# A change to a kernel

A Trainium2 kernel in Tile for eight cores. Each change is traced through the code before it is run; then its result is given, and at the end why.

## The inputs

From the reference program:

~~~python
D_MODEL = 1024
BATCH = 1
SEQ = 256
DEPTH = 2
DEC_BATCH = 1
DEC_SEQ = 512
PAST_LEN = 128
HEAD_DIM = 64
GRID_W = 64
NA_HEADS = 8
NA_WIN_ROWS = 8
NA_WIN_COLS = 16
NA_QCOLS = 16
NA_KCOLS = 32
GQA_Q_HEADS = 8
GQA_KV_HEADS = 2
AXIAL_THETA = 10000.0
DIFF_HEADS = 8
D_FF = 4 * D_MODEL
ROPE_THETA = 10000.0
Q_BLOCK = 128
NORM_EPS = 1e-6
QK_NORM_EPS = 1e-6
SUBLN_EPS = 1e-5
A_WIDTH = NA_HEADS * HEAD_DIM
B_Q_WIDTH = GQA_Q_HEADS * HEAD_DIM
B_KV_WIDTH = GQA_KV_HEADS * HEAD_DIM
EVEN_IN = 3 * A_WIDTH + B_Q_WIDTH + 2 * B_KV_WIDTH
EVEN_OUT = A_WIDTH + B_Q_WIDTH
EVEN_SPLITS = [A_WIDTH, 2 * A_WIDTH, 3 * A_WIDTH, 3 * A_WIDTH + B_Q_WIDTH,
               3 * A_WIDTH + B_Q_WIDTH + B_KV_WIDTH]
DIFF_WIDTH = 2 * DIFF_HEADS * HEAD_DIM
ODD_IN = 3 * DIFF_WIDTH
ODD_SPLITS = [DIFF_WIDTH, 2 * DIFF_WIDTH]
N_EVEN = (DEPTH + 1) // 2
N_ODD = DEPTH // 2
kernel_name = "hybrid_natten_gqa_diffattn_encoder"
_drawn_inputs = setup_float32
def setup_float32(seed: int = 0) -> dict:
    key = jax.random.key(0)
    ks = jax.random.split(key, 24)
    f32 = jnp.float32
    def normal(k, shape, scale):
        return jax.random.normal(k, shape, dtype=f32) * scale
    def gain(k, shape):
        return 1.0 + 0.02 * jax.random.normal(k, shape, dtype=f32)
    return {
        "x_prompt": normal(ks[0], (BATCH, SEQ, D_MODEL), 1.0),
        "x_sample": normal(ks[1], (DEC_BATCH, DEC_SEQ, D_MODEL), 1.0),
        "ln_mix_e": gain(ks[2], (N_EVEN, D_MODEL)),
        "w_in_e": normal(ks[3], (N_EVEN, D_MODEL, EVEN_IN), D_MODEL ** -0.5),
        "rpb": normal(ks[4], (N_EVEN, NA_HEADS, 2 * NA_WIN_ROWS - 1, 2 * NA_WIN_COLS - 1), 0.02),
        "q_norm_b": gain(ks[5], (N_EVEN, HEAD_DIM)),
        "k_norm_b": gain(ks[6], (N_EVEN, HEAD_DIM)),
        "w_out_e": normal(ks[7], (N_EVEN, EVEN_OUT, D_MODEL), EVEN_OUT ** -0.5),
        "ln_mix_o": gain(ks[8], (N_ODD, D_MODEL)),
        "w_in_o": normal(ks[9], (N_ODD, D_MODEL, ODD_IN), D_MODEL ** -0.5),
        "lambda_q1": normal(ks[10], (N_ODD, HEAD_DIM), 0.1),
        "lambda_k1": normal(ks[11], (N_ODD, HEAD_DIM), 0.1),
        "lambda_q2": normal(ks[12], (N_ODD, HEAD_DIM), 0.1),
        "lambda_k2": normal(ks[13], (N_ODD, HEAD_DIM), 0.1),
        "subln_g": gain(ks[14], (N_ODD, 2 * HEAD_DIM)),
        "w_out_o": normal(ks[15], (N_ODD, DIFF_WIDTH, D_MODEL), DIFF_WIDTH ** -0.5),
        "ln_mlp": gain(ks[16], (DEPTH, D_MODEL)),
        "w_up": normal(ks[17], (DEPTH, D_MODEL, D_FF), D_MODEL ** -0.5),
        "w_down": normal(ks[18], (DEPTH, D_FF, D_MODEL), D_FF ** -0.5),
        "ln_f": gain(ks[19], (D_MODEL,)),
    }
def setup_float32(seed=0):
    import zlib
    import numpy as np
    out = dict(_drawn_inputs(seed))
    spreads = {}
    factors = {'ln_mix_e': 8.0,
     'rpb': 8.0,
     'q_norm_b': 8.0,
     'k_norm_b': 8.0,
     'ln_mix_o': 5.414,
     'lambda_q1': 200.0,
     'subln_g': 134.715,
     'ln_f': 22.993,
     'lambda_q2': 64.0,
     'lambda_k2': 30.24,
     'ln_mlp': 3.363}
    for name, (base, spread) in spreads.items():
        noise = np.random.default_rng([zlib.crc32(name.encode()), seed]).standard_normal(out[name].shape)
        drawn = base * np.exp(spread * noise) if base else spread * noise
        out[name] = jnp.asarray(drawn.astype(out[name].dtype))
    for name, factor in factors.items():
        out[name] = (out[name] * factor).astype(out[name].dtype)
    return out
def setup_inputs():
    return {k: jnp.asarray(v).astype(jnp.bfloat16) for k, v in setup_float32(0).items()}
~~~

## The kernel

This version passes the check below. Parts that the changes do not touch are left out, as marked.

~~~python
import math
from contextlib import ExitStack
import ml_dtypes
import numpy as np
import concourse.bass as bass
from concourse import mybir
from concourse.masks import make_identity
AX = ("core_a", "core_b", "hbm")
F32, F16, BF16 = mybir.dt.float32, mybir.dt.float16, mybir.dt.bfloat16
ALU = mybir.AluOpType
ACTF = mybir.ActivationFunctionType
XAX = mybir.AxisListType.X
# ... lines 13 to 15 left out
U_SCALE = 0.125
def input_shard_spec():
    return {
        "w_up": (None, None, AX),
        "w_down": (None, AX, None),
# ... lines 21 to 37 stand in the diff
    prompt = [(p // 32) * 64 + 32 * j + p % 32 for j in range(2)]
    sample = [(p // 16) * 64 + 16 * j + p % 16 for j in range(4)]
    return np.stack(prompt + sample)
def _rope_tables():
    pos = _positions().astype(np.float32)
# ... lines 43 to 46 left out
    s0 = np.concatenate([-np.sin(ar), np.sin(ar), -np.sin(ac), np.sin(ac)], -1)
# ... lines 48 to 50 left out
    s1 = np.concatenate([-np.sin(a1), np.sin(a1)], -1)
    l0 = np.stack([c0, s0], 0).transpose(2, 0, 1, 3)
    l1 = np.stack([c1, s1], 0).transpose(2, 0, 1, 3)
# ... lines 54 to 76 left out
        self.name, self.t0, self.nt, self.groups = name, t0, nt, groups
# ... lines 78 to 84 left out
def kernel(tc, ins, outs):
# ... lines 86 to 91 left out
    N = 32
    with ExitStack() as es:
        cst = es.enter_context(tc.sbuf_pool(name="cst", bufs=1))
        wk = es.enter_context(tc.sbuf_pool(name="wk", bufs=1))
        rot = es.enter_context(tc.sbuf_pool(name="rot", bufs=3))
        nrm = es.enter_context(tc.sbuf_pool(name="nrm", bufs=1))
        dram = es.enter_context(tc.tile_pool(name="dram", bufs=1, space=bass.MemoryType.DRAM))
        psum = es.enter_context(tc.psum_pool(name="psum", bufs=1))
        def bank(shape, dt, tag):
            return psum.tile(shape, dt, name=tag, tag=tag, bufs={"mm": 3, "ml": 2, "tr": 2, "ov": 1}[tag])
        big = es.enter_context(tc.sbuf_pool(name="big", bufs=1))
        def tile(shape, dt, name, tag=None):
            return big.tile(shape, dt, name=name, tag=tag or name)
# ... lines 105 to 110 left out
        ones = cst.tile([128, 128], BF16, name="ones")
        nc.vector.memset(ones[:], 1.0)
        eps6 = cst.tile([128, 1], F32, name="eps6")
# ... lines 114 to 116 left out
        def after(inst, dep, reason):
            tc.add_manual_dep(inst.ins, dep.ins.name,
                              mybir.DependencyInfo(mybir.DependencyClass.Sync, mybir.DependencyReason.DATA), reason=reason)
# ... lines 120 to 135 left out
        for i, (slot, off, base) in enumerate(((0, pid * 64, 0), (1, pid * 64, 512), (2, pid * 64, 1536),
                                (3, kvp, 2048), (4, pid * 64, 1024), (5, kvp, 2176))):
# ... lines 138 to 147 left out
        nc.gpsimd.dma_start(out=gqk[:, 0, :], in_=ins["q_norm_b"][0].partition_broadcast(128))
        nc.gpsimd.dma_start(out=gqk[:, 1, :], in_=ins["k_norm_b"][0].partition_broadcast(128))
        braw = tile([128, 768], BF16, "braw")
        for c0, ni, nr, nk, r0, w in ((0, 16, 8, 8, 0, 48), (384, 32, 4, 4, 4, 96)):
            rows = nr + nk - 1
            win_dr = dram.tile([ni, rows, w], BF16, name=f"win_dr{c0}")
            src = tab_sb[r0 : r0 + rows, 32 if c0 == 0 else 0 :]
            src = bass.AP(src.tensor, src.offset, [src.ap[0], [1, ni], [1, w]])
            nc.gpsimd.dma_start(out=win_dr[:].rearrange("i r c -> r i c"), in_=src)
            wd = win_dr[:]
            last_small = nc.gpsimd.dma_start(
                out=braw[:, c0 : c0 + 384],
                in_=bass.AP(wd.tensor, wd.offset, [[w, nr], [rows * w, ni], [1, nk * w]]))
        wo, wup, wdn = {}, {}, {}
        wo[0] = cst.tile([128, 8, 1024], BF16, name="wo0", tag="wo")
        for half in range(2):
            for q in range(2):
                first_big = nc.sync.dma_start(
                    out=wo[0][64 * half : 64 * half + 64, 4 * q : 4 * q + 4],
                    in_=ins["w_out_e"][0, 512 * half + 256 * q : 512 * half + 256 * q + 256].rearrange("(a p) n -> p a n", p=64))
                after(first_big, last_small, "bias rows go first")
        w0 = cst.tile([128, 2, 4096], BF16, name="wmlp0")
        wup[0] = w0[:, 0].rearrange("p (a n) -> p a n", a=8)
# ... lines 171 to 184 stand in the diff
        sub_b = cst.tile([128, 1], BF16, name="sub_b")
        nc.sync.dma_start(out=sub_b[:], in_=ins["subln_g"][0].rearrange("(p a) -> p a", a=1))
        grow2 = cst.tile([32, 128], BF16, name="grow2")
        nc.sync.dma_start(out=grow2[0:8, :], in_=ins["ln_mix_o"][0].rearrange("(a p) -> a p", p=128))
        nc.sync.dma_start(out=grow2[8:24, :], in_=ins["ln_mlp"].rearrange("l (a p) -> (l a) p", p=128))
        nc.sync.dma_start(out=grow2[24:32, :], in_=ins["ln_f"].rearrange("(a p) -> a p", p=128))
        wio = cst.tile([128, 8, 512], BF16, name="wio")
        tab1 = cst.tile([128, 2, 6, 64], F16, name="tab1")
        wov = ins["w_in_o"][0].rearrange("(a p) n -> p a n", p=128)
        def load_wio(i):
            return nc.sync.dma_start(out=wio[:, :, 128 * i : 128 * i + 128], in_=wov[:, :, bass.ds(pid * 128 + 1024 * i, 128)])
# ... lines 196 to 208 stand in the diff
        for st in streams:
            st.V = tile([128, st.nt, 2, 128], F16, f"V_{st.name}")
            nc.vector.memset(st.V[:], 1.0)
        gps = bank([128, 1024], BF16, "tr")
        nc.tensor.transpose(gps[:, 0:8], grow[0:8, :], id_b[0:8, 0:8])
        gcol = cst.tile([128, 40], F32, name="gcol")
        nc.vector.tensor_scalar(gcol[:, 0:8], gps[:, 0:8], 32.0, None, ALU.mult)
        mhalf = cst.tile([128, 4], F32, name="mhalf")
        nc.vector.memset(mhalf[:], -0.5)
        def rsqrt(out, in_, n, eps):
            nc.gpsimd.tensor_scalar(out, in_, n * eps, None, ALU.add)
            nc.gpsimd.tensor_tensor(out, out, mhalf[:, 0 : out.shape[1]], ALU.pow)
        def rsqrt_ps(out, in_, eps):
            nc.scalar.activation(out, in_, ACTF.Ln, bias=eps)
            nc.scalar.activation(out, out, ACTF.Exp, scale=-0.5)
# ... lines 224 to 231 left out
        wv = tile([128, 8, 2, 64], F16, "wv")
        def prep_w():
            nc.vector.tensor_scalar(win[:, :, 0], win[:, :, 0], 0.125, None, ALU.mult)
            for kt in range(8):
                gk = gcol[:, kt : kt + 1]
                nc.vector.tensor_scalar(whi[:, kt], win[:, kt, 0:4], gk, None, ALU.mult)
                if kt < 5:
                    nc.vector.scalar_tensor_tensor(wlo[:, kt], win[:, kt, 0:4], gk, whi[:, kt], ALU.mult, ALU.subtract)
                else:
                    wf = rot.tile([128, 4, 64], F32, name="wf")
# ... lines 242 to 245 left out
        def front0(g):
            g.xT = tile([128, 8, 256], BF16, f"xT_{g.name}")
            ss = rot.tile([128, 2], F32, name=f"ss_{g.name}")
            def step(t):
                ps = bank([128, 8, 128], BF16, "ml")
                for kt in range(8):
                    nc.tensor.transpose(ps[:, kt], g.xt[:, t, 128 * kt : 128 * kt + 128], id_b[:])
                evac(g.xT[:, :, 128 * t : 128 * t + 128], ps[:], False)
                junk = nrm.tile([128, 1024], BF16, name="junk")
                nc.scalar.activation(junk[:], g.xt[:, t], ACTF.Square, accum_out=ss[:, t : t + 1])
                if t == 1:
                    g.rr = tile([128, 2], F32, f"rr_{g.name}")
                    rsqrt(g.rr[:], ss[:], 1024, 1e-6)
# ... lines 259 to 315 left out
        def rope_tables(tl):
            n = tl.stop - tl.start
            gains = gq32[:].unsqueeze(1).to_broadcast([128, n, 2, 64])
            tabs = [tab0[:, i, tl].unsqueeze(2).to_broadcast([128, n, 2, 64]) for i in range(2)]
            nc.gpsimd.tensor_tensor(tabg[:, 0, tl], tabs[0], gains, ALU.mult)
            for w in range(2):
                nc.gpsimd.tensor_tensor(halves(tabg[:, 1, tl], w), halves(tabs[1], w), halves(gains, 1 - w), ALU.mult)
        def rope0(g):
            sq, q1 = g.sq, g.q1
            gv = g.qk[:, :, 2:4]
            sm = rot.tile([128, 4], F32, name="sm")
            nc.vector.reduce_sum(sm[:], sq.rearrange("p t a d -> p (t a) d"), axis=XAX)
            rn = rot.tile([128, 2, 2], F32, name="rn")
            rsqrt_ps(rn[:].rearrange("p t a -> p (t a)"), sm[:], eps64[:])
            tl = slice(g.st.t0 + g.lt, g.st.t0 + g.lt + 2)
            nc.vector.tensor_tensor(q1, gv, tabg[:, 0, tl], ALU.mult)
            for w in range(2):
                nc.vector.tensor_tensor(halves(sq, w), halves(gv, 1 - w), halves(tabg[:, 1, tl], w), ALU.mult)
            nc.vector.tensor_tensor(q1, q1, sq, ALU.add)
            nc.vector.tensor_tensor(gv, q1, rn[:].unsqueeze(3).to_broadcast([128, 2, 2, 64]), ALU.mult)
        def attn0(g, head):
# ... lines 337 to 341 left out
            def scores(i):
# ... lines 343 to 345 left out
                ks = slice(128 * k0, 128 * k9)
                ps = bank([128, 512], F32, "mm")
                nc.tensor.matmul(ps[:, 0:n], qs, k1[:, ks], start=True, stop=False)
                nc.tensor.matmul(ps[:, 0:n], qs, k2[:, ks], start=False, stop=head == 1)
                if head == 0:
                    b = (bia_s[:, (0, 1, 1, 2)[j], k0 - j + 1 : k9 - j + 1] if nt == 4
                         else bia_p[:, j, 1 - j : 3 - j])
# ... lines 353 to 361 stand in the diff
                j, (k0, k9) = g.lt + i, rngs[i]
                pt = bank([128, 4, 128], F16, "tr")
                for q in range(k9 - k0):
                    nc.tensor.transpose(pt[:, q], es_[i][:, 128 * q : 128 * q + 128], id_h[:])
                evac(st.pT[head][:, k0:k9, 128 * j : 128 * j + 128], pt[:, 0 : k9 - k0], head == 1)
            def pv():
                po = bank([128, 256], F32, "ov")
# ... lines 369 to 372 left out
                for k, a, b, first, last in lst:
                    nc.tensor.matmul(po[:, a:b], st.V[:, k, head], st.pT[head][:, k, 128 * g.lt + a : 128 * g.lt + b], start=first, stop=last)
                vs, zs = (slice(64 * h, 64 * h + 64) for h in (head, 1 - head))
                rz = rot.tile([128, 256], F32, name="rz")
                nc.scalar.activation(rz[vs], po[zs], ACTF.Ln)
                nc.scalar.activation(rz[vs], rz[vs], ACTF.Exp, scale=-1.0)
                nc.vector.tensor_tensor(st.oT[vs, g.cols], po[vs], rz[vs], ALU.mult)
            return [lambda: scores(0), lambda: scores(1), lambda: transp(0), lambda: transp(1), pv]
        HALL = {"p": "xT_p", "s0": "whi", "s1": "qkT_s"}
        RX = {"p": "win", "s0": "wlo", "s1": "msk"}
        def alltoall(g, src, name, tag):
            f = src.shape[2]
            dst = tile([128, 8, f], F16, name, tag)
            with tc.collective(replica_groups=GROUPS, shared_outs=[dst[:]], sems=1, stream=g.name) as cc:
                (r,) = cc.sems
                inc = cc.remote_dma_broadcast_einops(dst[:], src, remote_sem=r, rearrange="R p S f -> S p R f")
                cc.wait_inc(r, inc, acquire=[dst[:]])
            return dst
        def allgather_h(g, h):
            dst = tile([128, 8, 8, N], F16, f"hall_{g.name}", HALL[g.name])
            with tc.collective(replica_groups=GROUPS, shared_outs=[dst[:]], sems=1, stream=g.name) as cc:
                (r,) = cc.sems
                inc = cc.remote_dma_broadcast_einops(dst[:], h[:], remote_sem=r, repeat="R p a f -> S p a R f")
                cc.wait_inc(r, inc, acquire=[dst[:]])
            return dst[:].rearrange("p a r f -> p a (r f)")
        def allgather(g, src, dt, name, tag):
            p, f = src.shape
            dst = cst.tile([p, 8, f], dt, name=name, tag=tag)
            with tc.collective(replica_groups=GROUPS, shared_outs=[dst[:]], sems=1, stream=g.name) as cc:
                (r,) = cc.sems
                inc = cc.remote_dma_broadcast_einops(dst[:], src, remote_sem=r, repeat="R p f -> S p R f")
                cc.wait_inc(r, inc, acquire=[dst[:]])
# ... lines 405 to 430 stand in the diff
            s = g.name
            def step():
                ps = bank([128, 512], F32, "ml")
                for dt in range(8):
                    for r in range(8):
                        nc.tensor.matmul(ps[:, N * dt : N * dt + N], wo[L][:, r, 128 * dt : 128 * dt + 128], g.orx[:, r],
                                         start=r == 0, stop=r == 7)
# ... lines 438 to 445 stand in the diff
            def up(ft):
                ps = bank([128, 512], F32, "ml")
                if ft == 0:
                    cur["u"] = tile([128, 4, 256], F16, f"u_{s}", f"qk_{s}")
                u = cur["u"]
                for kt in range(8):
                    m = nc.tensor.matmul(ps[:, 0:256], wup[L][:, kt, 128 * ft : 128 * ft + 128], g.hall[:, kt],
                                         start=kt == 0, stop=kt == 7)
                last[0] = m
                rl = rot.tile([128, 256], F16, name="rl")
                nc.scalar.activation(rl[:], ps[:, 0:256], ACTF.Relu, scale=U_SCALE)
                nc.vector.tensor_tensor(u[:, ft], rl[:], rl[:], ALU.mult)
            def down(dt):
                if dt == 0:
                    cur["p"] = tile([128, 8, 8, N], F16, f"part_{s}", f"x_{s}")
                part = cur["p"]
                ps = bank([128, 512], F32, "ml")
                for ft in range(4):
                    m = nc.tensor.matmul(ps[:, 0:256], wdn[L][:, ft, 128 * dt : 128 * dt + 128], cur["u"][:, ft],
                                     start=ft == 0, stop=ft == 3)
                last[0] = m
                evac(part[:, :, dt], ps[:, 0:256].rearrange("p (s f) -> p s f", s=8), dt % 2)
                if dt == 7:
                    g.rx = alltoall(g, part[:].rearrange("p s a f -> p s (a f)"), f"rx_{s}", RX[s])
            return [lambda f=f: up(f) for f in range(4)] + [lambda d=d: down(d) for d in range(8)]
        def mlp_sum(g, L):
            s = g.name
            def step():
                t4 = rot.tile([128, 4, 256], F16, name="t4", bufs=2)
                nc.vector.tensor_tensor(t4[:], g.rx[:, 0:4], g.rx[:, 4:8], ALU.add)
                nc.vector.tensor_tensor(t4[:, 0:2], t4[:, 0:2], t4[:, 2:4], ALU.add)
                t1 = rot.tile([128, 256], F32, name="t1", bufs=2)
                nc.vector.tensor_tensor(t1[:], t4[:, 0], t4[:, 1], ALU.add)
# ... lines 479 to 486 stand in the diff
            st.aT = tile([128, st.nt, st.T], F16, f"aT_{st.name}", "xT_s0" if st is SS else "pT0_p")
            st.oT = wk.tile([128, st.T], F16, name=f"oT1_{st.name}", tag=f"oT_{st.name}")
        def proj1(g):
            st, s = g.st, g.name
            cur = {}
            def mm(t):
                ps = bank([128, 512], F32, "mm")
                if t == 0:
                    cur["w"] = tile([128, 3, 2, 4, 64], F16, f"qk1_{s}", {"p": "tab0", "s0": "q3_s0", "s1": "q3_s1"}[s])
                for kt in range(8):
                    nc.tensor.matmul(ps[:, 0:384], g.hall[:, kt, 128 * t : 128 * t + 128], wio[:, kt, 0:384], start=kt == 0, stop=kt == 7)
# ... lines 498 to 500 left out
                if t == 1:
                    tl = slice(st.t0 + g.lt, st.t0 + g.lt + 2)
                    nc.vector.tensor_tensor(t1, qk, tab1[:, 0, tl].unsqueeze(2).to_broadcast([128, 2, 4, 64]), ALU.mult)
                    for a, b in ((0, 32), (32, 0)):
                        nc.vector.tensor_tensor(t2[:, :, :, a : a + 32], qk[:, :, :, b : b + 32],
                                                tab1[:, 1, tl, a : a + 32].unsqueeze(2).to_broadcast([128, 2, 4, 32]), ALU.mult)
                    nc.vector.tensor_tensor(t1, t1, t2, ALU.add)
            def transp():
                t1 = cur["w"][:, 1]
                ps = bank([128, 2, 256], F16, "tr")
# ... lines 511 to 514 left out
                nc.vector.tensor_copy(st.q1T[:, :, g.cols], ps[:])
            return [lambda t=t: mm(t) for t in range(2)] + [transp]
        def attn1(g):
            st = g.st
            nt, T = st.nt, st.T
# ... lines 520 to 539 stand in the diff
            def transp(i):
                j, (e, dg) = g.lt + i, cur[i]
                pt = bank([128, 4, 128], F32, "tr")
                for q in range(nt):
                    for c in range(2):
                        nc.tensor.matmul(pt[:, q], e[c][:, 128 * q : 128 * q + 128], dg[:, c], start=c == 0, stop=c == 1)
                evac(st.aT[:, :, 128 * j : 128 * j + 128], pt[:, 0:nt], True)
            def pv():
                po = cur["o"] = bank([128, 256], F32, "ov")
                for k in range(nt):
                    nc.tensor.matmul(po[:], st.V1[:, k], st.aT[:, k, g.cols], start=k == 0, stop=k == nt - 1)
                sq = cur["sq"] = rot.tile([128, 256], BF16, name="osq")
                nc.scalar.activation(sq[:], po[:], ACTF.Square)
            def norm():
                pss = bank([128, 256], F32, "ml")
                nc.tensor.matmul(pss[:], ones[:], cur["sq"][:], start=True, stop=True)
                r = rot.tile([128, 256], F32, name="or")
                rsqrt_ps(r[:], pss[:], lam[:, 5:6])
                nc.vector.scalar_tensor_tensor(st.oT[:, g.cols], cur["o"][:], subg[:], r[:], ALU.mult, ALU.mult)
                send_o(g)
# ... lines 560 to 570 stand in the diff
            pn = bank([128, 256], F32, "ml")
            for kt in range(8):
                nc.tensor.matmul(pn[0:N, 0:1], sq[:, kt], ones[:, 0:1], start=kt == 0, stop=kt == 7)
            r = rot.tile([N, 1], F32, name="fr")
            rsqrt_ps(r[:], pn[0:N, 0:1], eps6[0:N])
            yt = tile([N, 1024], BF16, f"yt_{s}", f"qk_{s}")
            nc.vector.tensor_scalar(yt[:], ps[0:N], r[:], None, ALU.mult)
            yall = allgather(g, yt[:], BF16, f"yall_{s}", "wo" if s == "s0" else "wmlp0")
            for jj in range(2):
                src = yall[:, 4 * jj : 4 * jj + 4]
                if g.st is SS:
                    ov = outs[1][0].rearrange("(q rr j c) d -> j rr c q d", q=4, rr=2, j=4)[g.lt + jj]
                    for rr in range(2):
                        (nc.sync if rr else nc.scalar).dma_start(out=ov[rr], in_=src[16 * rr : 16 * rr + 16])
                else:
                    ov = outs[0][0].rearrange("(r j c) d -> j c r d", r=4, j=2)[jj]
                    (nc.sync if jj else nc.scalar).dma_start(out=ov, in_=src)
# ... lines 588 to 590 left out
        def small_stuff():
            gps2 = bank([128, 1024], BF16, "tr")
            nc.tensor.transpose(gps2[:, 0:32], grow2[:], id_b[0:32, 0:32])
            nc.vector.tensor_scalar(gcol[:, 8:40], gps2[:, 0:32], 32.0, None, ALU.mult)
            lprod = cst.tile([128, 2, 64], F32, name="lprod")
            after(nc.gpsimd.tensor_scalar(wio[:, :, 0:128], wio[:, :, 0:128], 0.125, None, ALU.mult), last[0], "later")
            lp = nc.gpsimd.tensor_tensor(lprod[:], lamv[:, 0::2], lamv[:, 1::2], ALU.mult)
            after(lp, last[0], "later")
# ... lines 599 to 601 left out
            nc.scalar.activation(lex[:], lsum[:], ACTF.Exp)
# ... lines 603 to 612 left out
        P, A, B = G2, G0, G1
        fP, fA, fB = front0(P), front0(A), front0(B)
        run(fP)
        warm = bank([128, 512], F32, "mm")
# ... lines 617 to 621 left out
        nc.vector.tensor_scalar(gq32[:, 1], gqk[:, 1], 8.0, None, ALU.mult)
        tabg = cst.tile([128, 2, 6, 2, 64], F32, name="tabg")
        rope_tables(slice(0, 2))
        rope_tables(slice(2, 6))
# ... lines 626 to 629 left out
        def bias_sum(v0, v1):
            src = braw[:, 0:384] if v0 < 3 else braw[:, 384:768]
            b = nc.vector.tensor_tensor(
                bia[:, v0:v1], src.unsqueeze(1).to_broadcast([128, v1 - v0, 384]),
                msk[:, 384 * v0 : 384 * v1].rearrange("p (v c) -> p v c", c=384), ALU.add)
            after(b, last[0], "the projections go first")
# ... lines 636 to 638 left out
        def add(name, emit, pe, dve, *deps):
            steps[name] = (emit, pe, dve, deps)
        def chain(names, fs, pe, dve, *deps):
            for n, f in zip(names, fs):
                add(n, f, pe, dve, *deps)
                deps = ((n, 0.0),)
        for g, t0 in ((P, 0.0), (A, 9.6), (B, 12.4)):
# ... lines 646 to 652 stand in the diff
                for k in range(5):
                    n = f"v{t}{s}" if k == 4 else f"q{t}{k}{s}"
                    dep = [before] if g is P else [before, (f"f{t}{s}", 0.9)]
                    if g is P and t == 0:
                        dep.append((None, 9.4 + k))
                    add(n, pr.pop(0), 0.53, 0.25 if k == 4 else 0.0, *dep)
                    before = (n, 0.0)
            add(f"rp{s}", lambda g=g: (rope0(g), split_prep(g, 1)), 0.0, 2.3, (f"v1{s}", 0.0))
            add(f"keep{s}", lambda g=g: keep_x(g), 0.0, 0.0, (f"v1{s}", 0.0))
            add(f"sa{s}", lambda g=g: split_t(g, 0), 0.5, 0.5, (f"v1{s}", 2.0))
            add(f"sb{s}", lambda g=g: split_t(g, 1), 0.5, 0.5, (f"rp{s}", 4.0))
        add("small", small_stuff, 0.1, 1.2, ("v1s1", 1.0))
        add("biap", lambda: bias_sum(3, 5), 0.0, 0.5, ("sap", 0.0))
        add("biaS", lambda: bias_sum(0, 3), 0.0, 1.2, ("sas0", 0.0))
        add("allocS", lambda: alloc_p(SS), 0.0, 0.0, ("keeps0", 0.0), ("keeps1", 0.0))
        for g in (P, A, B):
            s, S = g.name, g is not P
            for hd, x in ((0, "a"), (1, "b")):
                fs = attn0(g, hd)
                mates = ["s0", "s1"] if S else ["p"]
                for i in range(2):
                    need = mates if hd or g is B or i or not S else ["s0"]
                    deps = [(f"s{x}{m}", 0.75) for m in need] + ([("allocS", 0.0)] if S else [])
                    if not hd:
                        deps.append(("biaS" if S else "biap", 0.0))
                    add(f"sc{x}{i}{s}", fs[i], 0.45 if S else 0.25, 0.55 if S else 0.34, *deps)
                    add(f"tr{x}{i}{s}", fs[2 + i], 0.25 if S else 0.12, 0.0 if hd else 0.25, (f"sc{x}{i}{s}", 1.65 if S else 1.1))
                add(f"pv{x}{s}", fs[4], 0.4 if S else 0.25, 0.34, (f"tr{x}0{s}", 0.75), (f"tr{x}1{s}", 0.75))
            add(f"so{s}", lambda g=g: send_o(g), 0.0, 0.0, (f"pva{s}", 1.3), (f"pvb{s}", 1.3))
# ... lines 682 to 694 stand in the diff
            add(f"t1{s}", p1[2], 0.35, 0.35, (f"p1{s}", 2.3))
            at = attn1(g)
# ... lines 697 to 704 stand in the diff
            def g():
# ... lines 706 to 712 stand in the diff
                        ("fi1s0", ["op1s1", "op1p"]), ("fi1p", ["d07s1"]), ("als0", ["pvas1", "pvbs1"]), ("p0p", ["v1s1"]),
                        ("pv1p", ["pvas1", "pvbs1"]), ("pv1p", ["pvas0", "pvbs0"])):
            f, pe, dve, deps = steps[n]
            steps[n] = (f, pe, dve, deps + tuple((o, 0.0) for o in olds))
        for n in ORDER:
            assert all(d is None or d in emitted for d, _ in steps[n][3]), n
            steps[n][0]()
            emitted.add(n)
        assert len(emitted) == len(steps)
~~~

## The check

Each version is built for the chip and then run in the instruction-level simulator with its race detector on. The run must end, and the outputs must be finite and agree with the reference within bounds. A version can fail by a data race, a semaphore race, a deadlock, NaN or inf, wrong values, a read of memory that it has not written, or a refusal by the build. The simulator fills memory that was never written with NaN and refuses most reads of bytes that still belong to an earlier tile. Tile gives a tile its slot at its first write; tiles of one tag take their slots in the order in which the code first writes them, while other ready work may be reordered; a deadlock over slots is found when the kernel is built.

## Change 1, to the kernel above

~~~diff
--- before.py
+++ after.py
@@ -21,17 +21,18 @@
         "rpb": (None, AX, None, None),
     }
 ORDER = """
-q00p f0s0 q01p f1s0 q02p q03p f0s1 v0p q10p q11p q12p q13p v1p keepp rpp q00s0 q01s0 q02s0 q03s0 v0s0 q10s0 sbp
-q11s0 q12s0 scb1p scb0p sap biap q13s0 v1s0 rps0 keeps0 trb0p q00s1 sca1p sca0p q01s1 trb1p f1s1 sas0 biaS pvbp sbs0
-tra1p q02s1 q03s1 tra0p v0s1 q10s1 q11s1 q12s1 q13s1 pvap v1s1 rps1 keeps1 allocS sca0s0 sop small sas1 op0p tra0s0
-sbs1 sca1s0 sca0s1 sca1s1 on0p scb1s0 tra1s0 scb0s0 scb0s1 scb1s1 tra0s1 tra1s1 trb1s0 pvas0 trb0s0 trb0s1 u00p
-pvas1 pvbs0 trb1s1 u01p sos0 u02p pvbs1 u03p op0s0 sos1 d00p d01p d02p on0s0 d03p d04p op0s1 d05p d06p d07p on0s1
-u00s0 u01s0 u02s0 su0p u03s0 u00s1 u01s1 u02s1 u03s1 d00s0 d01s0 d02s0 d03s0 d04s0 d05s0 fi0p alp d06s0 d07s0 d00s1
-d01s1 d02s1 d03s1 d04s1 d05s1 d06s1 su0s0 d07s1 p0p p1p fi0s0 als0 su0s1 t1p fi0s1 als1 sc11p sc10p p0s0 tr11p tr10p
-p1s0 pv1p p0s1 n1p p1s1 t1s0 op1p t1s1 on1p sc11s0 sc10s0 sc11s1 sc10s1 tr11s0 tr10s0 u10p pv1s0 u11p n1s0 u12p u13p
-tr11s1 tr10s1 op1s0 pv1s1 d10p d11p on1s0 n1s1 d12p d13p d14p d15p d16p d17p op1s1 u10s0 u11s0 su1p on1s1 u12s0
-u13s0 fi1p d10s0 d11s0 d12s0 u10s1 d13s0 u11s1 u12s1 u13s1 d14s0 d15s0 d16s0 d17s0 d10s1 d11s1 d12s1 d13s1 d14s1
-d15s1 d16s1 su1s0 d17s1 fi1s0 su1s1 fi1s1
+q00p q01p f0s0 f1s0 q02p q03p f0s1 f1s1 v0p q10p q11p q12p q13p v1p keepp q00s0 q01s0 q02s0 q03s0 rpp sap biap v0s0
+q10s0 q11s0 q12s0 q13s0 sbp v1s0 keeps0 q00s1 scb1p q01s1 q02s1 rps0 q03s1 v0s1 trb1p sca0p sas0 biaS sbs0 scb0p
+sca1p tra0p q10s1 q11s1 q12s1 q13s1 tra1p v1s1 keeps1 allocS pvap trb0p sca0s0 rps1 sas1 pvbp small sbs1 sop sca0s1
+sca1s1 scb1s1 tra0s0 scb0s1 scb0s0 sca1s0 trb1s1 trb0s1 scb1s0 op0p nx0p tra1s0 trb0s0 pvbs1 nq0p trb1s0 tra1s1 on0p
+pvas0 tra0s1 pvbs0 sos0 pvas1 u00p u01p sos1 u02p u03p op0s0 nx0s0 d00p nq0s0 d01p d02p on0s0 op0s1 nx0s1 d03p nq0s1
+d04p d05p on0s1 u00s0 u01s0 d06p d07p u02s0 u00s1 u01s1 u02s1 su0p nz0p u03s0 u03s1 nr0p d00s0 d01s0 d02s0 d03s0
+d04s0 d05s0 d06s0 d07s0 fi0p alp d00s1 d01s1 d02s1 d03s1 d04s1 d05s1 su0s0 nz0s0 d06s1 d07s1 p0p nr0s0 p1p fi0s0
+als0 su0s1 nz0s1 t1p nr0s1 fi0s1 als1 sc10p p0s0 sc11p tr10p p0s1 tr11p p1s1 pv1p p1s0 n1p t1s1 t1s0 sc10s1 op1p
+nx1p sc11s1 tr10s1 nq1p sc10s0 on1p tr11s1 sc11s0 tr10s0 pv1s1 u10p u11p n1s1 tr11s0 u12p pv1s0 u13p n1s0 d10p d11p
+op1s1 nx1s1 d12p nq1s1 d13p on1s1 op1s0 nx1s0 d14p nq1s0 d15p on1s0 d16p u10s1 u11s1 u12s1 u10s0 u11s0 u13s1 u12s0
+u13s0 d10s1 d11s1 d12s1 d13s1 d14s1 d15s1 d16s1 d17s1 d10s0 d17p d11s0 d12s0 d13s0 d14s0 d15s0 su1s1 nz1s1 d16s0
+d17s0 su1p nz1p nr1s1 fi1s1 su1s0 nz1s0 nr1p fi1p nr1s0 fi1s0
 """.split()
 def _positions():
     p = np.arange(128)
@@ -171,14 +172,12 @@
         wdn[0] = w0[:, 1].rearrange("p (a n) -> p a n", a=4)
         wup[1] = cst.tile([128, 8, 512], BF16, name="wup1")
         wdn[1] = cst.tile([128, 4, 1024], BF16, name="wdn1")
-        def load_mlp(L, part, half):
-            if part == 0:
-                a = slice(4 * half, 4 * half + 4)
-                return nc.sync.dma_start(out=wup[L][:, a], in_=ins["w_up"][L].rearrange("(a p) n -> p a n", p=128)[:, a])
-            a = slice(2 * half, 2 * half + 2)
-            return nc.sync.dma_start(out=wdn[L][:, a], in_=ins["w_down"][L].rearrange("(a p) n -> p a n", p=128)[:, a])
+        def load_mlp(L, i, n):
+            w, src, k = ((wup, "w_up", 8), (wdn, "w_down", 4))[i // n]
+            a = slice(k // n * (i % n), k // n * (i % n + 1))
+            return nc.sync.dma_start(out=w[L][:, a], in_=ins[src][L].rearrange("(a p) n -> p a n", p=128)[:, a])
         for i in range(4):
-            after(load_mlp(0, i // 2, i % 2), last_small, "bias rows go first")
+            after(load_mlp(0, i, 2), last_small, "bias rows go first")
         lamv = cst.tile([128, 4, 64], BF16, name="lamv")
         for i, nme in enumerate(("lambda_q1", "lambda_k1", "lambda_q2", "lambda_k2")):
             nc.sync.dma_start(out=lamv[:, i, :], in_=ins[nme][0].partition_broadcast(128))
@@ -196,13 +195,13 @@
         for i in range(3):
             after(load_wio(i), last_small, "bias rows go first")
         late = [lambda: nc.sync.dma_start(out=tab1[:], in_=nc.inline_tensor(l1, name="rope1")[:])]
-        late += [lambda i=i: load_mlp(1, i // 2, i % 2) for i in range(4)]
+        late += [lambda i=i: load_mlp(1, i, 4) for i in range(8)]
         def load_wo1(q):
             if q == 0:
                 wo[1] = cst.tile([128, 8, 1024], BF16, name="wo1", tag="wo")
-            return nc.sync.dma_start(out=wo[1][:, 2 * q : 2 * q + 2],
-                                     in_=ins["w_out_o"][0].rearrange("(a p) n -> p a n", p=128)[:, 2 * q : 2 * q + 2])
-        late += [lambda q=q: load_wo1(q) for q in range(4)]
+            return nc.sync.dma_start(out=wo[1][:, q : q + 1],
+                                     in_=ins["w_out_o"][0].rearrange("(a p) n -> p a n", p=128)[:, q : q + 1])
+        late += [lambda q=q: load_wo1(q) for q in range(8)]
         def paced(dep, n=1):
             for _ in range(min(n, len(late))):
                 after(late.pop(0)(), dep, "pace the weight loads")
@@ -353,9 +352,9 @@
                     for q in range(k9 - k0):
                         nc.tensor.matmul(ps[:, 128 * q : 128 * q + 128], msk[:, 1920:2048], b[:, q],
                                          start=False, stop=q == k9 - k0 - 1)
-                nm = rot.tile([128, 1], F32, name="nm")
+                nm = rot.tile([128, 1], F32, name="nm", bufs=6)
                 nc.vector.reduce_max(nm[:], ps[:, 0:n], axis=XAX, negate=True)
-                e = rot.tile([128, 512], F16, name="e")
+                e = rot.tile([128, 512], F16, name="e", bufs=6)
                 nc.scalar.activation(e[:, 0:n], ps[:, 0:n], ACTF.Exp, bias=nm[:])
                 es_[i] = e
             def transp(i):
@@ -405,26 +404,22 @@
             return dst
         def flat(t):
             return t[:].rearrange("p a f -> p (a f)")
-        def norm_cols(g, gidx, dt, then):
-            s, x = g.name, g.x
-            sq = nrm.tile([128, 8, N], BF16, name=f"nsq_{s}")
-            nc.scalar.activation(sq[:], x[:], ACTF.Square)
-            xg = nrm.tile([128, 8, N], F32, name=f"nxg_{s}")
-            nc.vector.tensor_tensor(xg[:], x[:], gcol[:, 8 * gidx : 8 * gidx + 8].unsqueeze(2).to_broadcast([128, 8, N]), ALU.mult)
-            def step():
-                ps = bank([128, 256], F32, "ml")
-                for kt in range(8):
-                    nc.tensor.matmul(ps[:, 0:N], ones[:], sq[:, kt], start=kt == 0, stop=kt == 7)
-                r = rot.tile([128, N], F32, name=f"nr_{s}")
-                rsqrt_ps(r[:], ps[:, 0:N], eps6[:])
-                h = nrm.tile([128, 8, N], dt, name=f"nh_{s}")
-                nc.vector.tensor_tensor(h[:], xg[:], r[:].unsqueeze(1).to_broadcast([128, 8, N]), ALU.mult)
-                then(h)
-            return step
-        def send_h(g):
-            def then(h):
-                g.hall = allgather_h(g, h)
-            return then
+        def squares(g):
+            g.sq2 = nrm.tile([128, 8, N], BF16, name=f"nsq_{g.name}")
+            nc.scalar.activation(g.sq2[:], g.x[:], ACTF.Square)
+        def gains(g, gidx, dt):
+            g.xg = nrm.tile([128, 8, N], dt, name=f"nxg_{g.name}", tag=f"nxg_{g.name}{dt}")
+            nc.vector.tensor_tensor(g.xg[:], g.x[:], gcol[:, 8 * gidx : 8 * gidx + 8].unsqueeze(2).to_broadcast([128, 8, N]), ALU.mult)
+        def norm_cols(g):
+            s = g.name
+            ps = bank([128, 256], F32, "ml")
+            for kt in range(8):
+                nc.tensor.matmul(ps[:, 0:N], ones[:], g.sq2[:, kt], start=kt == 0, stop=kt == 7)
+            r = rot.tile([128, N], F32, name=f"nr_{s}")
+            rsqrt_ps(r[:], ps[:, 0:N], eps6[:])
+            h = nrm.tile([128, 8, N], F16, name=f"nh_{s}")
+            nc.vector.tensor_tensor(h[:], g.xg[:], r[:].unsqueeze(1).to_broadcast([128, 8, N]), ALU.mult)
+            g.hall = allgather_h(g, h)
         def send_o(g):
             g.orx = alltoall(g, g.st.oT[:, g.cols].rearrange("p (s f) -> p s f", s=8), f"orx_{g.name}", None)
         def out_proj(g, L):
@@ -438,8 +433,7 @@
                 x1 = wk.tile([128, 8, N], F32, name=f"xm{L}_{s}", tag=f"x1_{s}")
                 nc.vector.tensor_tensor(flat(x1), flat(g.x), ps[:, 0:256], ALU.add)
                 g.x = x1
-                g.norm = norm_cols(g, 2 + L, F16, send_h(g))
-            return [step, lambda: g.norm()]
+            return [step, lambda: squares(g), lambda: gains(g, 2 + L, F32), lambda: norm_cols(g)]
         def mlp(g, L):
             s = g.name
             cur = {}
@@ -479,8 +473,9 @@
                 x2 = wk.tile([128, 8, N], F32, name=f"xd{L}_{s}", tag=f"x0_{s}")
                 nc.vector.scalar_tensor_tensor(flat(x2), t1[:], 1.0 / U_SCALE**2, flat(g.x), ALU.mult, ALU.add)
                 g.x = x2
-                g.norm = norm_cols(g, 1, F16, send_h(g)) if L == 0 else lambda: finish(g)
-            return [step, lambda: g.norm()]
+            if L == 0:
+                return [step, lambda: squares(g), lambda: gains(g, 1, F32), lambda: norm_cols(g)]
+            return [step, lambda: squares(g), lambda: gains(g, 4, BF16), lambda: finish(g)]
         def alloc1(st):
             st.V1 = tile([128, st.nt, 128], F16, f"V1_{st.name}", f"V_{st.name}")
             st.q1T = tile([128, 2, st.T], F16, f"q1T_{st.name}")
@@ -520,20 +515,20 @@
             cur = {}
             def scores(i):
                 j = g.lt + i
-                z = rot.tile([128, 4], F32, name="z1")
+                z = rot.tile([128, 4], F32, name="z1", bufs=6)
                 e = []
                 for c in range(2):
                     ps = bank([128, 512], F32, "mm")
                     cs = slice(64 * c, 64 * c + 64)
                     nc.tensor.matmul(ps[:, 0:T], st.q1T[cs, 0, 128 * j : 128 * j + 128], st.q1T[cs, 1], start=True, stop=True)
-                    nm = rot.tile([128, 1], F32, name="nm")
+                    nm = rot.tile([128, 1], F32, name="nm", bufs=6)
                     nc.vector.reduce_max(nm[:], ps[:, 0:T], axis=XAX, negate=True)
-                    ec = rot.tile([128, 512], F16, name=f"e{c}")
+                    ec = rot.tile([128, 512], F16, name=f"e{c}", bufs=4)
                     nc.scalar.activation(ec[:, 0:T], ps[:, 0:T], ACTF.Exp, bias=nm[:], accum_out=z[:, c : c + 1])
                     e.append(ec)
                 nc.vector.reciprocal(z[:, 2:4], z[:, 0:2])
                 nc.vector.tensor_tensor(z[:, 0:2], z[:, 2:4], lam[:, 3:5], ALU.mult)
-                dg = rot.tile([128, 2, 128], F16, name="dg")
+                dg = rot.tile([128, 2, 128], F16, name="dg", bufs=4)
                 for c in range(2):
                     nc.vector.tensor_scalar(dg[:, c], id_h[:], z[:, c : c + 1], None, ALU.mult)
                 cur[i] = e, dg
@@ -560,11 +555,7 @@
             return [lambda: scores(0), lambda: scores(1), lambda: transp(0), lambda: transp(1), pv, norm]
         def finish(g):
             s = g.name
-            x = g.x
-            sq = nrm.tile([128, 8, N], BF16, name=f"nsq_{s}")
-            nc.scalar.activation(sq[:], x[:], ACTF.Square)
-            xg = nrm.tile([128, 8, N], BF16, name=f"nh_{s}")
-            nc.vector.tensor_tensor(xg[:], x[:], gcol[:, 32:40].unsqueeze(2).to_broadcast([128, 8, N]), ALU.mult)
+            sq, xg = g.sq2, g.xg
             ps = bank([128, 1024], BF16, "tr")
             for kt in range(8):
                 nc.tensor.transpose(ps[0:N, 128 * kt : 128 * kt + 128], xg[:, kt], id_b[:])
@@ -646,7 +637,7 @@
             s = g.name
             if g is not P:
                 for t, f in enumerate(front0(g)):
-                    add(f"f{t}{s}", f, 0.55, 0.6, (None, t0))
+                    add(f"f{t}{s}", f, 0.55, 0.6, (f"f0{s}" if t else None, 0.0 if t else t0))
             pr = proj0(g)
             before = {"p": (None, 8.0), "s0": ("v1p", 0.0), "s1": ("v1s0", 0.0)}[s]
             for t in range(2):
@@ -682,13 +673,17 @@
             for L in range(2):
                 op = out_proj(g, L)
                 add(f"op{L}{s}", op[0], 1.2, 1.0, (f"so{s}", 2.0) if L == 0 else (f"n1{s}", 3.2), ("small", 0.0))
-                add(f"on{L}{s}", op[1], 0.15, 0.35, (f"op{L}{s}", 1.15))
+                add(f"nq{L}{s}", op[1], 0.0, 0.0, (f"op{L}{s}", 0.0))
+                add(f"nx{L}{s}", op[2], 0.0, 0.0, (f"op{L}{s}", 0.0))
+                add(f"on{L}{s}", op[3], 0.15, 0.35, (f"nq{L}{s}", 1.15), (f"nx{L}{s}", 0.0))
                 ml = mlp(g, L)
                 chain([f"u{L}{i}{s}" for i in range(4)], ml[:4], 1.05, 0.2, (f"on{L}{s}", 4.4))
                 chain([f"d{L}{i}{s}" for i in range(8)], ml[4:], 0.53, 0.17, (f"u{L}3{s}", 0.7))
                 su = mlp_sum(g, L)
                 add(f"su{L}{s}", su[0], 0.0, 1.7, (f"d{L}7{s}", 3.4))
-                add(f"fi{L}{s}", su[1], 0.15 if L == 0 else 0.8, 0.35, (f"su{L}{s}", 1.9))
+                add(f"nr{L}{s}", su[1], 0.0, 0.0, (f"su{L}{s}", 0.0))
+                add(f"nz{L}{s}", su[2], 0.0, 0.0, (f"su{L}{s}", 0.0))
+                add(f"fi{L}{s}", su[3], 0.15 if L == 0 else 0.8, 0.35, (f"nr{L}{s}", 1.9), (f"nz{L}{s}", 0.0))
             add(f"al{s}", (lambda g=g: alloc1(g.st)) if g is not B else (lambda: None), 0.0, 0.0, (f"fi0{s}", 0.0), *([("als0", 0.0)] if g is B else []))
             p1 = proj1(g)
             chain([f"p0{s}", f"p1{s}"], p1[:2], 1.58, 0.3, (f"fi0{s}", 4.4), (f"al{s}", 0.0))
@@ -697,8 +692,7 @@
             for i in range(2):
                 add(f"sc1{i}{s}", at[i], 0.43 if S else 0.25, 1.5 if S else 0.9, *[(f"t1{m}", 0.75) for m in mates])
                 add(f"tr1{i}{s}", at[2 + i], 0.63 if S else 0.3, 0.0, (f"sc1{i}{s}", 2.9 if S else 2.1))
-            hold = {"p": [], "s0": [("n1p", 0.8)], "s1": [("n1s0", 0.8)]}[s]
-            add(f"pv1{s}", at[4], 0.5 if S else 0.3, 0.0, (f"tr10{s}", 0.75), (f"tr11{s}", 0.75), *hold)
+            add(f"pv1{s}", at[4], 0.5 if S else 0.3, 0.0, (f"tr10{s}", 0.75), (f"tr11{s}", 0.75))
             add(f"n1{s}", at[5], 0.13, 0.4, (f"pv1{s}", 0.7))
         def with_load(name, n):
             f, *rest = steps[name]
@@ -706,7 +700,9 @@
                 f()
                 paced(last[0], n)
             steps[name] = (g, *rest)
-        for name, n in (("scb0s0", 2), ("pvbs0", 1), ("pvbs1", 1), ("u00s0", 1), ("u02s0", 1), ("d01s0", 1), ("d04s0", 1), ("u00s1", 1)):
+        for name, n in (*((n, 1) for n in ("q01s1", "v0s1", "q11s1", "v1s1", "sas1", "sca1s0", "sca1s1", "sbs1", "scb1s1")),
+                        *((f"u0{i}s0", 1) for i in (2, 3)), *((f"d0{i}s0", 1) for i in (1, 3, 5, 7)),
+                        ("u00s1" , 1), ("u02s1", 1)):
             with_load(name, n)
         scores0 = [f"sc{x}{i}{s}" for s in ("s0", "s1") for x in "ab" for i in range(2)]
         for n, olds in (("u02s0", ["op0s1"]), ("v1s1", ["sbp"]), ("d07p", ["sbs0"]), ("op0p", ["keepp"]), ("on0s1", scores0),
~~~

### Trace

1. The diff, hunk by hunk.
- ORDER is rewritten, with new step names `nq`, `nx`, `nr`, `nz`. It touches every tag whose slot passes from one step's tile to another's.
- `load_mlp(L, i, n)` cuts the loads into n pieces per weight (`wup`, `wdn`, SBUF).
- `late` grows to 1 + 8 + 8 loads; `load_wo1` moves one row block at a time.
- `nm` and `e` get bufs=6 in `attn0`.
- `norm_cols` is split into `squares`, `gains`, `norm_cols`; `send_h` goes. Tags `nsq_`, `nxg_{s}{dt}`, `nh_`.
- `out_proj` and `mlp_sum` return four steps.
- `attn1`: `z1` and `nm` 6; `e0`, `e1` and `dg` 4.
- `finish` uses `g.sq2`, `g.xg`.
- `f1` now depends on `f0`; the new steps are added; `hold` on `pv1` goes (PSUM tag `ov`, one slot).
- `with_load` names change.

2. ORDER: does the assertion `d in emitted` hold at every step? The first trips: `q00p q01p f0s0 f1s0`; `f1s0` needs `f0s0`, present. `q00s0` needs `v1p` and `f0s0`, present. `scb1p` needs `sbp`, emitted just before `v1s0`. `biaS` needs `sas0`, adjacent. `v1s1` needs `sbp`: yes. `allocS` needs `keeps0` and `keeps1`: both before. `sca0s0` has `need = ["s0"]`, so `sas0`, `allocS`, `biaS`: all before.
Middle: `pvbs1` needs `trb0s1` and `trb1s1`, both before it; `on0p` needs `nq0p`, `nx0p`; `pvas1` needs `tra0s1`, `tra1s1`; `on0s1` needs all eight `scores0` names, the last being `scb1s0`, earlier. `u02s0` needs `op0s1`; `als0` needs `pvas1`, `pvbs1`, `fi0s0`. `sc10s1` needs `t1s0` and `t1s1`; both stand immediately before.
Last: `su1p` follows `d17p`, `fi1p` follows `nr1p`, `nz1p` and `d07s1`, and `fi1s0` follows `op1s1`, `op1p`, `nr1s0`, `nz1s0`. Every `d1*`, `u1*` name occurs. No assertion fires.

3. Weight loads. For L=0, n=2: `k // n` is 4 rows of `wup` and 2 of `wdn`, i = 0..3 covering 0:4, 4:8, 0:2, 2:4. For L=1, n=4: i = 0..3 give 0:2 to 6:8 of `wup[1]`, i = 4..7 give single rows of `wdn[1]`. Both tiles are fully written.

4. Are all 17 `late` loads issued, and before their readers? The first nine names in ORDER are `q01s1 v0s1 q11s1 v1s1 sas1 sbs1 sca1s1 scb1s1 sca1s0`: `tab1` and eight MLP pieces. Then `u02s0 u00s1 u02s1 u03s0 d01s0 d03s0 d05s0 d07s0`: eight `wo1` pieces. `p0p`, the earliest `proj1` step, and the L=1 readers `op1p` and `u10p` come after `d07s0`. Complete.

5. `wo1` shares tag "wo" with `wo0`, one slot. Would the first write wait for a reader that the code emits later? The first `wo1` load is at `u02s0`; `op0p`, `op0s0`, `op0s1` are all emitted before, and the assertion on `u02s0` demands the last. Those matmuls need nothing from later loads on `nc.sync`, so no cycle forms there. `last[0]` is set outside the printed lines for the projections; `bias_sum` already hands it to `after` before `q01s1`, at `biap`.

6. `e` with six slots. First writes in order: scb1p, sca0p, scb0p, sca1p, sca0s0, sca0s1, sca1s1, scb1s1, scb0s1, scb0s0, sca1s0, scb1s0. The transposes `trb1p tra0p tra1p trb0p` precede `sca0s0`, so the slots start empty there. After `sca0s1 sca1s1 scb1s1` four are live; `tra0s0` frees one; `scb0s1 scb0s0 sca1s0` bring six. `trb1s1` and `trb0s1` free two before `scb1s0`, so five live afterwards. Never more than six.
Is strict rotation a danger? `scb1s0` is tile 12 and would then want sca0s1's slot, read by `tra0s1` later in ORDER. Slots are taken from a pool of free ones, though, and two are free at that point. No wait on later work.

7. `attn1`: `e0`, `e1`, `dg` have four slots; `sc10p sc11p` are both freed by `tr10p tr11p` before `sc10s1`. After that come sc10s1, sc11s1, (tr10s1), sc10s0, (tr11s1), sc11s0: at most two live. `z1` is smaller and is last read in its own step. `nm` has the same bufs=6 at both sites.

8. `hold` is gone: does the single `ov` slot lock? `po` in `attn1` lives from `pv1` to `n1`. ORDER has `pv1p p1s0 n1p`, then `pv1s1 u10p u11p n1s1`, then `pv1s0 u13p n1s0`. No second `ov` tile is first written between a `pv1` and its `n1`. The `attn0` uses end inside `pv`. So the removed dependency is still met by the order itself.

9. The norm split: which `g.x` do the late-bound steps see? `op0` sets `x1`, then `nq0`/`nx0`, then `on0`; `su0` sets `x2` only after the chain u, d; `nr0`/`nz0` read it; `op1` comes only after `n1`, hence after `fi0`. The gain column is `2 + L`, 1 and 4: columns 16 to 31, 8:16 and 32:40, as before; `small` writes them before `op0p`.
Could the new function `gains` be damaged by the assignment `gains = gq32[:]...` in `rope_tables`? That name is local to `rope_tables`; the closure name is intact.

10. Slots in `nrm` (one each): `nsq_p` from `nq0p` is last read in `on0p`, and `nr0p` is emitted later; likewise for all groups. `nxg` F32 is read in `on`/`fi0` before the next `nx`. BF16 uses its own tag, so shapes and dtypes do not mix; `finish` transposes BF16 `xg` with `id_b`, a matching dtype into a BF16 bank. Those bytes are written by `nz1`, asserted before `fi1`.

11. Shared `big` tags. `hall_p` takes "xT_p" after all p projections; `hall_s0` takes "whi" after `v1s1`; `hall_s1` takes "qkT_s" after all scores. `rx_s1` takes "msk" at `d07s1`, after `biaS` and all `sca*`. `aT` for the sample takes "xT_s0", read by the layer-0 projections as printed. `st.oT` is rebound at `als0`, after `sos0` and `sos1`, so both sends named the old tile.
`rps1` now follows `allocS`, whose body is left out. A tile with a hidden tag takes its slot only at first write, and the printed first write of the sample's `pT` is `tra0s0`, after `rps1 sas1 sbs1`; a write inside `alloc_p` itself cannot be judged from the printed lines.

12. The end: `yall_s1` and `yall_p` share "wmlp0". Now `fi1s1` precedes `fi1p`; by then all L=0 `u`, `d` steps are emitted, and `yall_p` waits for the output DMAs of `yall_s1`, emitted within `fi1s1`. `yall_s0` takes "wo" after `op1p op1s1 op1s0`. Each gather names its destination in `shared_outs` and reads it only after `wait_inc(..., acquire=...)`; all cores run the one ORDER, so the s1-before-s0 turn is the same on each.

13. Space: `e` adds 3 x 1024, `e0` and `e1` 2048, `dg` 512, `nxg` BF16 3 x 512 bytes, with `nm` and `z1` small: about 7 KiB per partition. The total cannot be formed with the allocations left out; the Trainium skill's SBUF page gives roughly 208 KiB usable, and the guess is that there is room.

14. Weighing: no definite fault is found. The riskiest new access is the single `ov` slot without `hold`, closed by `pv1s1 u10p u11p n1s1 tr11s0 u12p pv1s0`; next is `scb1s0`'s `e` tile, closed by `trb1s1 trb0s1` before it. What remains is the unseen space sum and `alloc_p`. The forecast is a pass.

Verdict before the run: it passes the check (chance of passing: 82 in 100).

### Result

The version passed the check.

## Why change 1 passed

A near version deadlocked:

~~~text
concourse.bass_interp.DeadlockException: Deadlock detected!
Tile e_878 (needed by I-879, InstActivation from kernel.py::357) is waiting for a slot of tag 'e' (without tag= or offset=, a tile's tag is its name) of pool 'rot' (bufs=3); all of that tag's slots are held by e_831, e_842, e_851.
Tile mm_895 (needed by I-896, InstMatmult from kernel.py::346) is waiting for a slot of tag 'mm' (without tag= or offset=, a tile's tag is its name) of pool 'psum' (bufs=3); all of that tag's slots are held by mm_873, mm_880, mm_887.
If the tiles on a line above must be live at the same time, raise bufs= for their tag or give some of them another tag.
[cut]
~~~

From that version to this one (the hunks that bear on the fault; 10 others are left out):

~~~diff
--- before.py
+++ after.py
@@ -22,15 +22,16 @@
     }
 ORDER = """
-q00p f1s0 q01p f0s0 q02p f1s1 q03p v0p q10p q11p q12p q13p v1p keepp rpp q00s0 q01s0 q02s0 q03s0 sap biap v0s0 q10s0
-q11s0 sca1p q12s0 sbp f0s1 tra1p sca0p scb1p scb0p q13s0 v1s0 rps0 keeps0 tra0p q00s1 trb0p q01s1 q02s1 trb1p sas0
-biaS q03s1 v0s1 sbs0 q10s1 pvap q11s1 q12s1 pvbp q13s1 v1s1 rps1 keeps1 allocS sca0s0 sop small sas1 op0p tra0s0
-sbs1 sca1s0 sca0s1 sca1s1 on0p scb1s0 scb0s0 scb1s1 scb0s1 trb1s0 tra1s1 trb0s0 tra1s0 tra0s1 trb1s1 pvbs0 trb0s1
-pvas0 pvas1 pvbs1 u00p sos0 u01p sos1 u02p op0s0 u03p op0s1 d00p on0s0 d01p d02p d03p on0s1 d04p d05p d06p d07p
-u00s0 u01s0 u02s0 u00s1 su0p u03s0 u01s1 u02s1 d00s0 d01s0 d02s0 d03s0 d04s0 d05s0 d06s0 d07s0 u03s1 fi0p alp d00s1
-d01s1 d02s1 d03s1 d04s1 su0s0 d05s1 d06s1 d07s1 p0p fi0s0 als0 p1p su0s1 t1p p0s0 sc11p fi0s1 als1 sc10p p1s0 tr11p
-tr10p pv1p t1s0 n1p p0s1 p1s1 op1p t1s1 on1p sc11s0 sc10s0 sc10s1 sc11s1 tr11s0 tr10s0 u10p pv1s0 tr10s1 n1s0 tr11s1
-u11p pv1s1 u12p n1s1 op1s0 u13p on1s0 d10p d11p op1s1 d12p d13p d14p on1s1 d15p u10s0 u11s0 u12s0 u13s0 u10s1 d10s0
-d11s0 d12s0 u11s1 u12s1 d13s0 d14s0 d15s0 d16s0 d17s0 u13s1 d16p d17p d10s1 d11s1 d12s1 su1s0 d13s1 d14s1 d15s1
-d16s1 su1p d17s1 fi1s0 fi1p su1s1 fi1s1
+q00p q01p f0s0 f1s0 q02p q03p f0s1 f1s1 v0p q10p q11p q12p q13p v1p keepp q00s0 q01s0 q02s0 q03s0 rpp sap biap v0s0
+q10s0 q11s0 q12s0 q13s0 sbp v1s0 keeps0 q00s1 scb1p q01s1 q02s1 rps0 q03s1 v0s1 trb1p sca0p sas0 biaS sbs0 scb0p
+sca1p tra0p q10s1 q11s1 q12s1 q13s1 tra1p v1s1 keeps1 allocS pvap trb0p sca0s0 rps1 sas1 pvbp small sbs1 sop sca0s1
+sca1s1 scb1s1 tra0s0 scb0s1 scb0s0 sca1s0 trb1s1 trb0s1 scb1s0 op0p nx0p tra1s0 trb0s0 pvbs1 nq0p trb1s0 tra1s1 on0p
+pvas0 tra0s1 pvbs0 sos0 pvas1 u00p u01p sos1 u02p u03p op0s0 nx0s0 d00p nq0s0 d01p d02p on0s0 op0s1 nx0s1 d03p nq0s1
+d04p d05p on0s1 u00s0 u01s0 d06p d07p u02s0 u00s1 u01s1 u02s1 su0p nz0p u03s0 u03s1 nr0p d00s0 d01s0 d02s0 d03s0
+d04s0 d05s0 d06s0 d07s0 fi0p alp d00s1 d01s1 d02s1 d03s1 d04s1 d05s1 su0s0 nz0s0 d06s1 d07s1 p0p nr0s0 p1p fi0s0
+als0 su0s1 nz0s1 t1p nr0s1 fi0s1 als1 sc10p p0s0 sc11p tr10p p0s1 tr11p p1s1 pv1p p1s0 n1p t1s1 t1s0 sc10s1 op1p
+nx1p sc11s1 tr10s1 nq1p sc10s0 on1p tr11s1 sc11s0 tr10s0 pv1s1 u10p u11p n1s1 tr11s0 u12p pv1s0 u13p n1s0 d10p d11p
+op1s1 nx1s1 d12p nq1s1 d13p on1s1 op1s0 nx1s0 d14p nq1s0 d15p on1s0 d16p u10s1 u11s1 u12s1 u10s0 u11s0 u13s1 u12s0
+u13s0 d10s1 d11s1 d12s1 d13s1 d14s1 d15s1 d16s1 d17s1 d10s0 d17p d11s0 d12s0 d13s0 d14s0 d15s0 su1s1 nz1s1 d16s0
+d17s0 su1p nz1p nr1s1 fi1s1 su1s0 nz1s0 nr1p fi1p nr1s0 fi1s0
 """.split()
 def _positions():
@@ -352,7 +353,7 @@
                         nc.tensor.matmul(ps[:, 128 * q : 128 * q + 128], msk[:, 1920:2048], b[:, q],
                                          start=False, stop=q == k9 - k0 - 1)
-                nm = rot.tile([128, 1], F32, name="nm")
+                nm = rot.tile([128, 1], F32, name="nm", bufs=6)
                 nc.vector.reduce_max(nm[:], ps[:, 0:n], axis=XAX, negate=True)
-                e = rot.tile([128, 512], F16, name="e")
+                e = rot.tile([128, 512], F16, name="e", bufs=6)
                 nc.scalar.activation(e[:, 0:n], ps[:, 0:n], ACTF.Exp, bias=nm[:])
                 es_[i] = e
~~~

The easiest place to break is tag `e` around the sample scores, where each tile stays live from its `sc` step to its `tr` step. The deciding rule is from the code's tags and Tile: tiles of one tag are first written in code order, and a slot is freed only when its readers have run.

The near version had three `e` slots and `sca1s0 sca0s1 sca1s1 on0p scb1s0 scb0s0 scb1s1 scb0s1 trb1s0 tra1s1`. The holders `e_831`, `e_842`, `e_851` are, by that order, those of `sca1s0`, `sca0s1` and `sca1s1`, and `e_878` is that of `scb1s0`. The first following `tr` tile belongs to `trb1s0`, which reads `e_878`; the transposes that would free a holder come after it in tag `tr`. Meanwhile three score banks fill (`mm_873`, `mm_880`, `mm_887`), and `mm_895`, likely `scb0s1`, waits too.

Here `e = rot.tile([128, 512], F16, name="e", bufs=6)` covers the peak of six, reached at `sca1s0`; `trb1s1 trb0s1` then free two before `scb1s0`. By count, three slots would lock this ORDER as well, since `tra1s0` would be the fourth transpose and its tile the seventh (not run).

The original kernel with three slots was protected by `scb1s0 tra1s0`: a holder was transposed first.

On a chip. No chip run of this version is shown, and a pass in the simulator leaves that open.

The trace in hindsight. A sentence is false: step 8 ends by saying that the removed dependency is still met by the order, but `hold` asked for `n1s0` before `pv1s1`, and this ORDER emits `pv1s1` and `n1s1` before `pv1s0` and `n1s0`. What the single slot needs, each `n1` before the next `pv1`, does hold. Step 6 decided it: four live, one freed, six at `sca1s0`, five after `scb1s0`, all recounted right. It did not add that tag `tr` also fixes the order in which slots come free.

Step 11 rested on the left-out `alloc_p` body, on `proj0`, whose reads it called printed though that body is left out, and on a stream name that is not printed; step 13 could form no total and guessed that there was room. Step 5 left the setting of `last[0]` for the projections unseen. The pass settles these doubts for the build and the simulator only. The `ov` doubt of step 8 closes by order: each `n1` precedes the next `pv1`.

To carry over. When a reordered schedule holds more score tiles between producer and consumer, count the live tiles of that tag against `bufs`, and check that the next consumer in the order of its own tag reads a tile that already has a slot.
